# A change to a kernel

A Trainium2 kernel in raw Bass. Each change is traced through the code before it is run; then its result is given, and at the end why.

## The inputs

From the reference program:

~~~python
D_MODEL = 1024
BATCH = 1
SEQ = 512
DEPTH = 1
DEC_BATCH = 1
DEC_SEQ = 32
PAST_LEN = 128
CHUNK = 64
WINDOW = 128
WIN_CHUNKS = WINDOW // CHUNK
BAND = (WIN_CHUNKS + 1) * CHUNK
D_MIX = D_MODEL
HEAD_DIM = 64
N_HEADS = 8
N_KV_HEADS = 2
GQA_GROUP = N_HEADS // N_KV_HEADS
D_ATTN = N_HEADS * HEAD_DIM
D_KV = N_KV_HEADS * HEAD_DIM
D_CONV = D_MIX - D_ATTN
CONV_WIDTH = 3
D_FF = 2816
D_PLE = 256
RMS_EPS = 1e-6
ATTN_SCALE = HEAD_DIM ** -0.5
Q_END = D_ATTN
K_END = Q_END + D_KV
V_END = K_END + D_KV
B_END = V_END + D_CONV
C_END = B_END + D_CONV
D_IN = C_END + D_CONV
kernel_name = 'hymba_swa_sink_shortconv_macaron_ple_step'
_drawn_inputs = setup_inputs
def setup_inputs(seed: int = 0) -> dict:
    key = jax.random.key(seed)
    ks = iter(jax.random.split(key, 40))
    nrm = lambda shape, scale=1.0: jax.random.normal(next(ks), shape, jnp.float32) * scale
    gain = lambda dim: 1.0 + nrm((DEPTH, dim), 0.01)
    return {
        'x_prompt': nrm((BATCH, SEQ, D_MODEL)),
        'x_sample': nrm((DEC_BATCH, DEC_SEQ, D_MODEL)),
        'cache_attn_k': nrm((DEPTH, DEC_BATCH, WINDOW, N_KV_HEADS, HEAD_DIM)),
        'cache_attn_v': nrm((DEPTH, DEC_BATCH, WINDOW, N_KV_HEADS, HEAD_DIM)),
        'cache_conv': nrm((DEPTH, DEC_BATCH, CONV_WIDTH - 1, D_CONV)),
        'p_prompt': nrm((DEPTH, BATCH, SEQ, D_PLE)),
        'p_sample': nrm((DEPTH, DEC_BATCH, DEC_SEQ, D_PLE)),
        'norm_ffn1_pre': gain(D_MODEL),
        'w_ffn1_gate_up': nrm((DEPTH, D_MODEL, 2 * D_FF), D_MODEL ** -0.5),
        'w_ffn1_down': nrm((DEPTH, D_FF, D_MODEL), D_FF ** -0.5),
        'norm_ffn1_post': gain(D_MODEL),
        'norm_mix_pre': gain(D_MODEL),
        'w_in': nrm((DEPTH, D_MODEL, D_IN), D_MODEL ** -0.5),
        'conv_w': nrm((DEPTH, CONV_WIDTH, D_CONV), CONV_WIDTH ** -0.5),
        'attn_sinks': nrm((DEPTH, N_HEADS), 0.5),
        'norm_attn_out': gain(D_ATTN),
        'norm_conv_out': gain(D_CONV),
        'w_out': nrm((DEPTH, D_MIX, D_MODEL), D_MIX ** -0.5),
        'norm_mix_post': gain(D_MODEL),
        'norm_ffn2_pre': gain(D_MODEL),
        'w_ffn2_gate_up': nrm((DEPTH, D_MODEL, 2 * D_FF), D_MODEL ** -0.5),
        'w_ffn2_down': nrm((DEPTH, D_FF, D_MODEL), D_FF ** -0.5),
        'norm_ffn2_post': gain(D_MODEL),
        'norm_ple_pre': gain(D_MODEL),
        'w_ple_gate': nrm((DEPTH, D_MODEL, D_MODEL), D_MODEL ** -0.5),
        'w_ple_proj': nrm((DEPTH, D_PLE, D_MODEL), D_PLE ** -0.5),
        'norm_ple_post': gain(D_MODEL),
    }
def setup_inputs(seed=0):
    import zlib
    import numpy as np
    out = dict(_drawn_inputs(seed))
    spreads = {}
    factors = {'norm_ffn1_pre': 5.996,
     'norm_ffn1_post': 8.0,
     'norm_mix_pre': 3.765,
     'attn_sinks': 64.0,
     'norm_attn_out': 198.06,
     'norm_conv_out': 198.196,
     'norm_mix_post': 46.658,
     'norm_ffn2_pre': 197.291,
     'norm_ffn2_post': 200.0,
     'norm_ple_pre': 171.639,
     'norm_ple_post': 200.0,
     'cache_conv': 4.669}
    for name, (base, spread) in spreads.items():
        noise = np.random.default_rng([zlib.crc32(name.encode()), seed]).standard_normal(out[name].shape)
        drawn = base * np.exp(spread * noise) if base else spread * noise
        out[name] = __import__('jax').numpy.asarray(drawn.astype(out[name].dtype))
    for name, factor in factors.items():
        out[name] = (out[name] * factor).astype(out[name].dtype)
    return out
~~~

## The kernel

This version passes the check below. Parts that the changes do not touch are left out, as marked.

~~~python
from contextlib import ExitStack
import concourse.bass as bass
from concourse import mybir
F32 = mybir.dt.float32
F32R = mybir.dt.float32r
ALU = mybir.AluOpType
ACT = mybir.ActivationFunctionType
AX_X = mybir.AxisListType.X
P = 128
SLOTS = 4
MAXK = 11
A, B = 0, 1
def encoder_layer(nc, t):
    SEQ, D = t["x_prompt"].shape[1:]
    DEC = t["x_sample"].shape[1]
    T = SEQ + DEC
    HT = T // 2
    KD = D // P
    FF = t["w_ffn1_down"].shape[1]
    KF = FF // P
    WINDOW = t["cache_attn_k"].shape[2]
    KP = t["p_prompt"].shape[3] // P
    DA = t["norm_attn_out"].shape[1]
    KA = DA // P
    CHUNK, DH = 64, 64
# ... lines 26 to 28 left out
    TB = SEQ - HT
    XT = SEQ // P + 1
    VE = DA + 2 * P
    assert KF == 2 * MAXK and KD + KP <= MAXK and WINDOW == P and D == 2 * DA and KD == 8 and KA == 4
    MIX = ["k", "v", "q0", "q1", "q2", "q3", "c0", "x0", "c1", "x1", "b0", "b1",
# ... lines 34 to 41 left out
    for name, n, un, kt in STAGES:
        C0[name], U0[name] = chunks, units
        chunks, units = chunks + n, units + un
# ... lines 45 to 49 left out
    DOWN_GROUPS = KD // 2
    LEAD = 3
    slot_of = [(c + (2 if c >= C0["mix"] + MIX.index("b2") else 0)) % SLOTS for c in range(NCHUNK)]
    before = [max([b for b in range(c) if slot_of[b] == slot_of[c]], default=None) for c in range(NCHUNK)]
# ... lines 54 to 61 left out
    PAIRS = [(i, h) for g in range(0, NCL, 2) for h in (0, 1) for i in range(g, min(g + 2, NCL))]
# ... lines 63 to 67 left out
    BLOCK = {1: (0, 0), 2: (0, 1), 7: (1, 2), 5: (1, 3), 6: (2, 4), 3: (2, 5), 4: (3, 6)}
# ... lines 69 to 81 left out
    FFN = {"up1": 0, "down1": 0, "up2": 1, "down2": 1}
# ... lines 83 to 86 left out
    SUM0 = {"start": 0, "down1": 2, "mix": 6, "out": 10, "down2": 14, "ple": 18}
# ... lines 88 to 90 left out
    TASKS = [(c, p) for p in range(2) for c in range(NCH)] + [("sample", 0)]
    NTASK = len(TASKS)
    MIX_ATTN0 = 10
    ctx = ExitStack()
    with ctx:
# ... lines 96 to 106 left out
        rpre = sb("rpre", [P, 2, HT])
# ... lines 108 to 118 left out
        X_LO = WEIGHTS + 2 * SLOTS * MAXK * P * 4
# ... lines 120 to 127 left out
        y_down = at(X_LO, ("y_down", [P, KD, T], F32))
# ... lines 129 to 145 left out
        zq, cv, cinp, ac, zk, rs, den = at(
# ... lines 147 to 149 left out
        (m_hi, zv, v_band, probs, probs_t, k_cache, v_cache, k_new, k_own, v_own, conv_rows, conv_new, rmix, ssm,
         sinks, sink, nsink, mx, nm, se, es) = at(
# ... lines 152 to 156 left out
             ("rmix", [P, 2, HT], F32), ("ssm", [P, 4, HT], F32),
             ("sinks", [P, 8], F32), ("sink", [P, 3, 2], F32), ("nsink", [P, 3, 2], F32),
             ("mx", [P, 2, 2], F32), ("nm", [P, 2, 2], F32), ("se", [P, 2, 2], F32), ("es", [P, 2, 2], F32))
        y_out = at(UPPER + 20 * TILE, ("y_out", [P, KD, T], F32))
        pT_hi, pT_lo, y_ple, p_tok, out_tok, y_gain, rms_tok, rstd_tok = at(
            LOWER, ("pT_hi", [P, 2 * KP, T], F32R), ("pT_lo", [P, 2 * KP, T], F32R), ("y_ple", [P, KD, T], F32),
            ("p_tok", [P, XT, T], F32), ("out_tok", [P, XT, D], F32), ("y_gain", [P, KD, T], F32),
# ... lines 164 to 170 stand in the diff
            if stage_of[c][:2] != "up":
                return w_split[:, slot_of[c], part, 0:width_of[c], :]
            return w_up3[:, part] if slot_of[c] == 3 else w_up[:, slot_of[c], part]
        def x_high(ci, k, h):
            t, k = (x_hi_up, k) if ci in (0, 2) else (x_hi_a, k) if k < KD - 2 else (x_hi_b, k - (KD - 2))
            return t[:, k, h * HT:(h + 1) * HT]
        def x_low(ci, k, h):
            return (x_lo_up if ci in (0, 2) else x_lo)[:, k, h * HT:(h + 1) * HT]
# ... lines 179 to 202 left out
        x_in = [sem(f"x_in{i}") for i in range(XT)]
# ... lines 204 to 207 left out
        first_squared, squared, summed, sum_done = sem("first_squared"), sem("squared"), sem("summed"), sem("sum_done")
        rooted, inverted = sem("rooted"), sem("inverted")
# ... lines 210 to 227 left out
        scored, max_made, neg_max, sink_arg = sem("scored"), sem("max_made"), sem("neg_max"), sem("sink_arg")
        exp_made, den_made, den_inv, probs_ready = sem("exp_made"), sem("den_made"), sem("den_inv"), sem("probs_ready")
        turned_p, probs_turned, pv_done, attn_ready = sem("turned_p"), sem("probs_turned"), sem("pv_done"), sem("attn_ready")
        m_scaled, m_hi_made, m_ready = sem("m_scaled"), sem("m_hi_made"), sem("m_ready")
        p_turned, p_hi_made, p_ready = sem("p_turned"), sem("p_hi_made"), sem("p_ready")
# ... lines 233 to 235 left out
        MIX_UNITS = [(m, h) for g in range(0, len(MIX), 4) for h in (A, B)
# ... lines 237 to 242 left out
        def task_keys(d):
            c = TASKS[d][0]
            return WINDOW + DEC if c == "sample" else min(c + 1, 3) * CHUNK
# ... lines 246 to 294 left out
        def psum(n):
            return bank[:, n % 4, 0:HT]
        def half(tile, k, h):
            return tile[:, k, h * HT:(h + 1) * HT]
        def gain(name, k):
# ... lines 300 to 306 stand in the diff
            return P if tt < XT - 1 else DEC
        def out_banks(tt):
            return (misc[:, 0:2], misc[:, 2:4], misc[:, 0:2], misc[:, 2:4], bank[:, 0:2])[tt]
        TOKEN_SUMS = [((0, 1), misc[:, 3]), ((2, 3, 4), bank[:, 3])]
        def sum_place(n):
            return 2 * (n % 2) if SUM0["mix"] <= n < SUM0["out"] else SUM_HALF[n]
        def sum_bank(n):
            return misc[:, sum_place(n), 0:HT]
        block = ctx.enter_context(nc.Block())
        @block.sync
        def _(sp):
# ... lines 318 to 341 left out
            def load_short(cs):
                for c in cs:
                    wait_raw(c)
                    for dst, src in chunk_loads(c):
                        sp.dma_start(dst, src).then_inc(w_loaded[slot_of[c]], 16)
            def load_gains():
                rows = "a (k p) -> (a k) p"
                for name in ("norm_ffn1_post", "norm_mix_pre", "norm_mix_post", "norm_ffn2_pre", "norm_ffn2_post",
                             "norm_ple_pre", "norm_ple_post"):
                    sp.dma_start(g_rows[COL[name]:COL[name] + KD, :], t[name].rearrange(rows, p=P)).then_inc(g_in, 16)
                for name, n, src in (("norm_conv_out", KA, t["norm_conv_out"].rearrange(rows, p=P)),
                                     ("conv_w", 3 * KA, t["conv_w"].rearrange("a j (k p) -> (a j k) p", p=P)),
                                     ("cache_conv", 2 * KA, t["cache_conv"].rearrange("a b j (k p) -> (a b j k) p", p=P))):
                    sp.dma_start(g_rows[COL[name]:COL[name] + n, :], src).then_inc(g_in, 16)
# ... lines 356 to 365 left out
            sp.dma_start(x_tok[0:DEC, XT - 1, :], t["x_sample"][0]).then_inc(x_in[XT - 1], 16)
            for s, d in (("up1", "down1"), ("up2", "down2")):
# ... lines 368 to 374 left out
                if s == "up1":
                    mix, flat, rows = C0["mix"], "a b w g d -> (a b w) (g d)", "a b j (k p) -> (a b j k) p"
                    load_short(range(mix, mix + SLOTS))
                    sp.wait_ge(unit_done, U0["mix"])
                    for name, dst in (("k", k_cache), ("v", v_cache)):
                        sp.dma_start(dst[:], t[f"cache_attn_{name}"][0, 0].rearrange("w g d -> w (g d)")).then_inc(cache_in, 16)
# ... lines 381 to 396 left out
            sp.dma_start(p_tok[0:DEC, XT - 1, 0:KP * P], t["p_sample"][0, 0]).then_inc(p_in, 16)
            load_short(range(C0["ple"] + SLOTS, NCHUNK))
            for tt in range(XT):
                dst = t["y_prompt"][0, tt * P:(tt + 1) * P, :] if tt < XT - 1 else t["y_sample"][0]
                for part in range(2):
                    cols = slice(part * D // 2, (part + 1) * D // 2)
                    sp.wait_ge(out_made, 2 * tt + part + 1)
                    sp.dma_start(dst[:, cols], out_tok[0:token_tile(tt), tt, cols]).then_inc(stored, 16)
            sp.wait_ge(stored, 16 * 2 * XT)
            sp.wait_ge(state_moved, 16 * 2)
        @block.gpsimd
        def _(pool):
# ... lines 409 to 414 left out
            def add(s, dst, first, i=0, per=0):
# ... lines 416 to 419 left out
                if first:
                    nc.gpsimd.tensor_copy(dst, sq[:, s % 2, :]).then_inc(summed, 1)
                else:
                    pool.wait_ge(summed, i * per + s)
                    nc.gpsimd.tensor_tensor(dst, dst, sq[:, s % 2, :], ALU.add).then_inc(summed, 1)
# ... lines 425 to 453 left out
            last_group(groups(SQ0["down1"], 2, DOWN_GROUPS), 2)
            pool.wait_ge(unit_done, U0["mix"])
# ... lines 456 to 466 left out
            last_group(groups(SQ0["down2"], 2, DOWN_GROUPS), 2)
# ... lines 468 to 471 left out
        def _(act):
# ... lines 473 to 485 left out
            def root(n, size):
                act.wait_ge(sum_done, n + 1)
                nc.scalar.activation(sum_bank(n), sum_bank(n), ACT.Sqrt, bias=eps[:], scale=1.0 / size)\
                    .then_inc(rooted, 1)
            def high(ci, k, h):
# ... lines 491 to 582 left out
            def evacuate(u, y_tile, s, i=0):
                act.wait_ge(unit_done, i * 4 + (u + 1))
                square(psum(u), s, i, 4).then_inc(squared, 1)
                nc.scalar.activation(y_tile, psum(u), ACT.Copy).then_inc(y_ready, 1)
# ... lines 587 to 595 left out
            def p_hi(n):
                act.wait_ge(p_turned, n + 1)
                for dst, src in p_parts(pT_hi, n):
                    i = nc.scalar.activation(dst, src, ACT.Copy)
                i.then_inc(p_hi_made, 1)
            def last_group(c, step, ci, s_a, n0, with_p=False):
                step(A, 0), step(A, 1)
# ... lines 603 to 614 stand in the diff
                root(n0 + 2, D)
            def up_stage(n, s, d, ci, s_b, n_pre):
                c0 = C0[s]
                chain(ci, B, s_b, {} if ci else {2: lambda: root(0, D)})
                up_gate(s, 0)
                up_gate(s, 1)
                root(n_pre, D)
# ... lines 622 to 644 left out
            def down_stage(s, ci):
                g0, s0, n0, last, n = C0[s], SQ0[s], SUM0[s], DOWN_GROUPS - 1, FFN[s]
                for g in range(H_EARLY, len(H_GROUPS)):
                    hidden_hi(n, A, g)
                split_hi(g0 + 2), split_hi(g0 + 3)
                for g in range(len(H_GROUPS)):
                    hidden_hi(n, B, g)
                def step(i):
                    return lambda h, j: evacuate(U0[s] + 2 * h + j, half(y_down, i * 2 + j, h), s0 + 2 * h + j, i)
                group(g0, step(0))
                with act.Fori(1, last) as i:
                    group(g0, step(i), i)
                sl = s0 + 4 * last
                def last_step(h, j):
                    evacuate(U0[s] + 4 * last + 2 * h + j, half(y_down, 2 * last + j, h), sl + h * (2 + KD) + j)
                last_group(g0 + 4 * last, last_step, ci, sl + 2, n0, s == "down2")
# ... lines 661 to 664 left out
            for k in range(KD):
                if k % 2:
                    act.wait_ge(x_turned, k + 1)
                    nc.scalar.activation(r[:, k, 0:SEQ], misc[:, k % 4, :], ACT.Copy).then_inc(r_loaded_act, 1)
# ... lines 669 to 676 left out
            up_stage(0, "up1", "down1", 0, KD, 1)
            down_stage("down1", 1)
            def mix_first():
                chain(1, B, SQ0["mix"] - KD)
                root(SUM0["down1"] + 3, D)
            def softmax_exp(d):
# ... lines 683 to 689 stand in the diff
            def copy_probs(d):
                act.wait_ge(turned_p, d + 1)
                segs = segments(d)
                for n, (_, rows, place, _) in enumerate(segs):
                    a = nc.scalar.activation(
                        probs_t[0:rows, d % 2, 2 * place:2 * place + 2, :],
                        bT[0:rows, 2 * place * P:(2 * place + 2) * P].rearrange("p (g q) -> p g q", g=2), ACT.Copy)
                a.then_inc(probs_turned, 1)
            def mix_squares(first, last):
                for j in range(first, last):
                    n, k = MIX_SQUARES[j]
                    h, kind = divmod(n, 2)
                    if kind:
                        act.wait_ge(z_ready, MIX_UNITS.index((f"b{k}", h)) + 1)
                    else:
                        act.wait_ge(attn_ready, TASKS_A if h == A else NTASK)
                    square(half(ac, kind * KA + k, h), SQ0["mix"] + j).then_inc(squared, 1)
# ... lines 707 to 720 left out
            nc.scalar.activation(v_band[:, 0:4, :], bS.rearrange("p (m c) -> p m c", m=4), ACT.Copy).then_inc(band_ready, 1)
            act.wait_ge(turned_v, 2)
            nc.scalar.activation(v_band[:, 4:7, :], bT[:, 0:3 * P].rearrange("p (m c) -> p m c", m=3), ACT.Copy)
            nc.scalar.activation(v_band[0:CHUNK, 7, :], bT[0:CHUNK, 3 * P:4 * P], ACT.Copy).then_inc(band_ready, 1)
# ... lines 725 to 728 left out
            nc.scalar.activation(k_own[:], bS[0:DEC, 3 * P:4 * P], ACT.Copy).then_inc(band_ready, 1)
# ... lines 730 to 757 left out
            nc.scalar.activation(conv_new[:], bT[0:4 * KA, 0:P], ACT.Copy).then_inc(conv_out, 1)
# ... lines 759 to 802 left out
            def token_roots(k):
                act.wait_ge(sum_done, SUM0["ple"] + k + 1)
                tiles, columns = TOKEN_SUMS[k]
                whole = [tt for tt in tiles if tt < XT - 1]
                i = nc.scalar.activation(rms_tok[:, whole[0]:whole[-1] + 1], columns[:, 0:len(whole)], ACT.Sqrt,
                                         bias=eps[:], scale=1.0 / D)
                if XT - 1 in tiles:
                    i = nc.scalar.activation(rms_tok[0:DEC, XT - 1:XT], columns[0:DEC, len(whole):len(whole) + 1],
                                             ACT.Sqrt, bias=eps[0:DEC], scale=1.0 / D)
                i.then_inc(tok_rooted, 1)
            ple_gate(0)
            chain(3, B, SQ0["ple"] - KD)
# ... lines 815 to 822 stand in the diff
                    token_roots(0)
                if g == 2 * DOWN_GROUPS - 1:
                    nc.scalar.activation(rms_tok[:, XT:XT + 1], eps[:], ACT.Sqrt)
# ... lines 826 to 834 left out
        def _(dve):
# ... lines 836 to 839 left out
            def invert(n, dst):
                dve.wait_ge(rooted, n + 1)
                nc.vector.reciprocal(dst, sum_bank(n)).then_inc(inverted, 1)
                dve.wait_ge(inverted, n + 1)
            def chain_r(ci, h, y, n, after={}):
                post, e0 = CHAIN[ci][0], 16 * (ci - 1) + 8 * h
                def scale(k):
                    nc.vector.tensor_tensor(half(y, k, h), sum_bank(n), half(y, k, h), ALU.mult).then_inc(y_scaled, 1)
                invert(n, sum_bank(n))
                scale(0)
                for k in range(KD):
                    if k + 1 < KD:
                        scale(k + 1)
                    dve.wait_ge(y_scaled, e0 + k + 1)
                    nc.vector.scalar_tensor_tensor(half(r, k, h), half(y, k, h), gain(post, k), half(r, k, h),
                                                   ALU.mult, ALU.add).then_inc(r_ready, 1)
                    if k in after:
                        after[k]()
            def chain_lo(ci, h, ks=range(KD)):
                for k in ks:
                    dve.wait_ge(x_hi_made, 16 * ci + 8 * h + k + 1)
                    nc.vector.scalar_tensor_tensor(x_low(ci, k, h), half(r, k, h), gain(CHAIN[ci][1], k),
                                                   x_high(ci, k, h).bitcast(F32), ALU.mult, ALU.subtract)\
                        .then_inc(x_ready, 1)
# ... lines 864 to 884 left out
            def token_block(n, i):
                dst, a, b, op = ((4, t_raw[:, 0], x12[:], ALU.subtract), (3, x12[:], t_raw[:, 5], ALU.subtract),
# ... lines 887 to 890 left out
                nc.vector.tensor_tensor(t_raw[:, dst], a, b, op).then_inc(t_made[n], 1)
# ... lines 892 to 1026 left out
            def p_lo(n):
                dve.wait_ge(p_hi_made, n + 1)
                for (dst, src), (hi, _) in zip(p_parts(pT_lo, n), p_parts(pT_hi, n)):
                    i = nc.vector.tensor_tensor(dst, src, hi.bitcast(F32), ALU.subtract)
                i.then_inc(p_ready, 1)
            def last_group(c, ci, y, n0, with_p=False):
                def splits():
# ... lines 1034 to 1045 stand in the diff
                if ci == 2:
                    chain_lo(ci, A)
                elif not with_p:
                    chain_lo(ci, A, range(KD // 2, KD))
            def down_stage(s, ci):
                g0, last, n = C0[s], DOWN_GROUPS - 1, FFN[s]
                for g in range(H_EARLY, len(H_GROUPS)):
                    hidden_lo(n, A, g)
                split_lo(g0 + 2), split_lo(g0 + 3)
                for g in range(len(H_GROUPS)):
                    hidden_lo(n, B, g)
                second_half(g0)
                with dve.Fori(1, last) as i:
                    second_half(g0, None, i)
                last_group(g0 + 4 * last, ci, y_down, SUM0[s], s == "down2")
            def rest_of_gains():
                rest = slice(KD, nrows)
                dve.wait_ge(turned_g, 2)
                nc.vector.tensor_copy(gT[:, rest], misc[:, 2, rest]).then_inc(g_made, 1)
# ... lines 1065 to 1077 left out
            for k in range(0, KD, 2):
                dve.wait_ge(x_turned, k + 1)
                nc.vector.tensor_copy(r[:, k, 0:SEQ], misc[:, k % 4, :]).then_inc(r_loaded, 1)
# ... lines 1081 to 1097 left out
            def evacuate(v):
                (tile, h), u = MIX_UNITS[v], U0["mix"] + v
# ... lines 1100 to 1102 left out
                if kind == "v":
                    nc.vector.tensor_tensor(zv[:, h * HT:(h + 1) * HT], ps, scale, ALU.mult).then_inc(z_ready, 1)
                    return
                if kind == "q":
# ... lines 1107 to 1115 left out
                    for a, b, dst in pieces:
                        src, by = ps[:, a:b], scale[:, a:b]
                        if len(dst.shape) == 3:
                            src, by = (z.rearrange("p (c n) -> p c n", n=CHUNK) for z in (src, by))
# ... lines 1120 to 1123 left out
                if kind in "xb":
# ... lines 1125 to 1127 left out
                    dve.wait_ge(z_part, count["part"])
                if kind == "x":
                    dve.wait_ge(z_ready, MIX_UNITS.index((f"c{j}", h)) + 1)
                if kind == "b":
                    dve.wait_ge(conv_step, count[f"cv{j}{h}"])
                for n, (a, b) in enumerate(ranges):
# ... lines 1134 to 1141 left out
                    if kind == "x":
                        dst = cinp[:, j, token + pad:token + pad + b - a]
                        i = nc.vector.tensor_tensor(dst, dst, tmp[:, a:b], ALU.mult)
                    if kind == "b":
                        src = cv[:, j, token + pad - 2:token + pad - 2 + b - a]
                        i = nc.vector.tensor_tensor(ac[:, KA + j, token:token + b - a], src, tmp[:, a:b], ALU.mult)
                i.then_inc(z_ready, 1)
                if kind == "x":
# ... lines 1150 to 1153 left out
                    dst = cv[:, j, a:a + n]
                    for tap in range(3):
                        src, w = cinp[:, j, a + tap:a + tap + n], gain("conv_w", tap * KA + j)
                        if tap == 0:
                            i = nc.vector.tensor_scalar(dst, src, w, None, ALU.mult)
                        else:
                            dve.wait_ge(conv_step, count["conv"])
                            i = nc.vector.scalar_tensor_tensor(dst, src, w, dst, ALU.mult, ALU.add)
                        i.then_inc(conv_step, 1)
                        count["conv"] += 1
# ... lines 1164 to 1171 stand in the diff
                    .then_inc(neg_max, 1)
                dve.wait_ge(neg_max, d + 1)
                nc.vector.tensor_tensor(se[:, b, :], sink[:, p, :], nm[:, b, :], ALU.add).then_inc(sink_arg, 1)
            def softmax_scale(d):
                b, n = d % 2, task_keys(d)
                dve.wait_ge(exp_made, d + 1)
# ... lines 1178 to 1185 left out
            def attention_out(d):
                c, p = TASKS[d]
                dve.wait_ge(pv_done, d + 1)
                if c == "sample":
                    dst = ac[:, 0:KA, SEQ:T]
                else:
                    dst = ac[:, 2 * p:2 * p + 2, c * CHUNK:(c + 1) * CHUNK]
                nc.vector.tensor_copy(dst, bO[:, 0:P].rearrange("p (t n) -> p t n", n=dst.shape[2]))\
                    .then_inc(attn_ready, 1)
            def mix_scale(n):
                h, kind = divmod(n, 2)
                invert(SUM0["mix"] + n, rmix[:, kind, :])
                for k in range(KA):
                    src = half(ac, kind * KA + k, h)
                    nc.vector.tensor_tensor(src, src, rmix[:, kind, :], ALU.mult).then_inc(m_scaled, 1)
# ... lines 1201 to 1208 left out
            def sinks_by_row():
                dve.wait_ge(sink_in, 16)
                for e in range(2):
                    rows = slice(e * DH, (e + 1) * DH)
# ... lines 1213 to 1215 left out
                for q in range(4):
                    rows = slice(q * DEC, (q + 1) * DEC)
                    nc.vector.tensor_copy(sink[rows, 2, :], sinks[rows, q:8:4]).then_inc(sinks_made, 1)
                dve.wait_ge(sinks_made, 6)
                nc.vector.tensor_scalar(nsink[:], sink[:], -1.0, None, ALU.mult).then_inc(sinks_made, 1)
                dve.wait_ge(sinks_made, 7)
            c0 = C0["mix"]
# ... lines 1223 to 1235 stand in the diff
                if v < 8 and v >= 4:
                    split_lo(c0 + SLOTS + v % 4)
                if v > 8 and (v - 1) % 8 >= 4 and v <= 32:
                    split_lo(c0 + SLOTS + 4 * ((v - 1) // 8) + (v - 1) % 4)
                if v == 32:
                    for s, at in enumerate((SEQ, T + 2)):
# ... lines 1242 to 1271 left out
            def ple_mul(g):
                i, h = PLE_UNITS[g]
                for m in range(2):
                    u = U0["ple"] + 4 * g + 2 + m
                    dve.wait_ge(gate_act, PAIR0["ple"] + 2 * g + m + 1)
                    dve.wait_ge(unit_done, u + 1)
                    nc.vector.tensor_tensor(half(y_ple, 2 * i + m, h), psum(u), tG[:, m, :], ALU.mult).then_inc(h_made, 1)
# ... lines 1279 to 1288 left out
            def finish(tt):
# ... lines 1290 to 1292 left out
                for part in range(2):
                    out = out_tok[0:n, tt, part * D // 2:(part + 1) * D // 2]
                    nc.vector.scalar_tensor_tensor(out, out_banks(tt)[0:n, part, :], rstd_tok[0:n, tt:tt + 1], out,
# ... lines 1296 to 1303 stand in the diff
            invert(SUM0["down2"] + 3, rpre[:, B, :])
            for g in range(2, 2 * DOWN_GROUPS):
                ple_gate(g)
                ple_mul(g)
# ... lines 1308 to 1317 left out
        def _(pe):
            def product(u, tiles, hooks=None, marks=None):
                n = len(tiles)
                for k, (c, kk, hi, lo) in enumerate(tiles):
# ... lines 1322 to 1326 left out
                    mm = nc.tensor.matmul(psum(u), wl, hi, start=False, stop=(k == n - 1))
                    if marks and k in marks:
                        mm.then_inc(marks[k], 1)
                mm.then_inc(unit_done, 1)
            def all_sums(n, size=None):
                pe.wait_ge(summed, SUMMED[n])
                last = [m for m in range(n) if sum_place(m) == sum_place(n)]
# ... lines 1334 to 1341 stand in the diff
                for k in ks:
                    wait(k)
                    if k in hooks:
                        hooks[k]()
                    for u, c, ready in pair:
                        if k == 0:
                            ready()
                        for part in (0, 1):
                            nc.tensor.matmul(psum(u), chunk_part(c, part)[:, k, :], high(k, h),
                                             start=(k == 0 and part == 0), stop=False)
            def lo_pass(u, c, low, h, wait=None):
                for k in range(KD):
                    if wait:
                        wait(k)
# ... lines 1356 to 1369 stand in the diff
                    if n in hooks_lo:
                        hooks_lo[n]()
            def x_tiles(ci, c, h):
# ... lines 1373 to 1383 left out
            def seven(n, s):
                for j, p in SEVEN:
                    split, place = BLOCK[p]
# ... lines 1387 to 1408 left out
                    for k in range(4):
# ... lines 1410 to 1413 left out
                        mm = nc.tensor.matmul(out, lo[:, k, :], x_h, start=False, stop=(k == 3), skip_group_check=True)
                    mm.then_inc(product_done[n], 1)
            def up_stage(n, s, ci, hooks_hi, second, n_pre, after_b=lambda: None):
                for h in (A, B):
                    units = [(U0[s] + 2 * p + m, C0[s] + 2 * PAIRS[p][0] + m, lambda p=p, m=m: up_ready(s, p, m))
                             for p in (2 * h, 2 * h + 1) for m in range(2)]
                    if h == A:
# ... lines 1421 to 1427 stand in the diff
                    for m in range(2):
                        up_ready(s, p, m)
                        product(U0[s] + 2 * p + m, x_tiles(ci, C0[s] + 2 * PAIRS[p][0] + m, PAIRS[p][1]))
# ... lines 1431 to 1452 left out
            def down_stage(s, n, hooks_b):
                last = DOWN_GROUPS - 1
                down_group(s, 0, n)
                with pe.Fori(1, last) as i:
                    down_group(s, i, n)
                down_group(s, last, n, hooks_b)
            def turn(dst, src, n=P):
                return nc.tensor.transpose(dst, src, ident[0:n, 0:n])
            pe.wait_ge(consts, 4)
            pe.wait_ge(g_first_in, 16)
            turn(bank[:, 0, 0:KD], g_rows[0:KD, :], KD).then_inc(turned_g, 1)
            for k in range(KD):
                if k >= 4:
                    pe.wait_ge(r_loaded_act if k % 2 else r_loaded, (k - 4) // 2 + 1)
                for i in range(XT - 1):
                    if k == 0:
                        pe.wait_ge(x_in[i], 16)
                    tr = turn(misc[:, k % 4, i * P:(i + 1) * P], x_tok[:, i, k * P:(k + 1) * P])
                tr.then_inc(x_turned, 1)
            pe.wait_ge(x_in[XT - 1], 16)
            for k in range(KD):
                tr = turn(bank[:, 3, k * DEC:(k + 1) * DEC], x_tok[0:DEC, XT - 1, k * P:(k + 1) * P], DEC)
            tr.then_inc(x_turned, 1)
            def turn_gains():
                pe.wait_ge(g_in, 16 * 12)
                turn(misc[:, 2, 0:nrows], g_rows[:], nrows).then_inc(turned_g, 1)
# ... lines 1479 to 1497 stand in the diff
                if d:
                    pe.wait_ge(probs_turned, d)
                for first, rows, place, _ in segments(d):
                    for g in range(2):
                        at = (2 * place + g) * P
                        tr = turn(bT[0:rows, at:at + P], probs[:, d % 2, g, first:first + rows])
                tr.then_inc(turned_p, 1)
            def weigh(d):
                pe.wait_ge(probs_turned, d + 1)
# ... lines 1507 to 1514 stand in the diff
                mm.then_inc(pv_done, 1)
            def turn_kv(part):
                if part == 0:
                    pe.wait_ge(z_ready, 8)
                    for m in range(4):
                        tr = turn(bS[:, m * P:(m + 1) * P], zv[:, m * CHUNK:m * CHUNK + P])
                    tr.then_inc(turned_v, 1)
                    for m in range(4, 7):
                        tr = turn(bT[:, (m - 4) * P:(m - 3) * P], zv[:, m * CHUNK:m * CHUNK + P])
                    turn(bT[0:CHUNK, 3 * P:4 * P], zv[:, 7 * CHUNK:SEQ]).then_inc(turned_v, 1)
                else:
# ... lines 1526 to 1530 left out
                    turn(bS[0:DEC, 3 * P:4 * P], zk[:, SEQ + WINDOW:SEQ + WINDOW + DEC]).then_inc(turned_v, 1)
            def mix_ready(v):
                tile, h = MIX_UNITS[v]
                if h == A:
                    pe.wait_ge(lo_made, split_no[C0["mix"] + MIX.index(tile)])
                if v < 4:
                    pe.wait_ge(y_ready, Y0["down1"] + 2 * KD - 3 + v)
                else:
                    pe.wait_ge(z_ready, v - 3)
# ... lines 1540 to 1548 stand in the diff
                if v in (8, 9):
                    turn_kv(v - 8)
                d = v - MIX_ATTN0
# ... lines 1552 to 1564 stand in the diff
                    pe.wait_ge(rows_made, 1)
                    pe.wait_ge(probs_turned, NTASK)
                    turn(bT[0:4 * KA, 0:P], conv_rows[:].rearrange("p s r k -> p (s r k)")).then_inc(conv_turned, 1)
            def out_ready(v):
                if v % 8 < 4:
                    pe.wait_ge(lo_made, split_no[C0["out"] + v // 8 * 4 + v % 4])
                if v < 4:
                    pe.wait_ge(z_ready, len(MIX_UNITS) - 3 + v)
# ... lines 1573 to 1577 left out
            for v in range(2 * KD):
                i, h, pos = v // 8, v % 8 // 4, v % 4
                if i == 0 and pos == 0:
                    units = [(U0["out"] + w, C0["out"] + w % 4, lambda w=w: out_ready(w)) for w in range(v, v + 4)]
                    hooks = {6: lambda: all_sums(SUM0["mix"] + 3)} if h == A else {}
                    hi_pass(units[0:2], m_high, h, lambda k: pe.wait_ge(m_hi_made, 8 * h + k + 1), hooks)
                    hi_pass(units[2:4], m_high, h, lambda k: None)
                    for n, (u, c, _) in enumerate(units):
                        lo_pass(u, c, lambda k, h: half(m_lo, k, h), h, None if n else lambda k: pe.wait_ge(
                            m_ready, 8 * h + k + 1))
                if i:
                    out_ready(v)
                    c = C0["out"] + 4 + pos
                    product(U0["out"] + v, [(c, k, half(m_hi, k, h), half(m_lo, k, h)) for k in range(KD)],
                            {6: lambda: all_sums(n1)} if v == 12 else None)
            up_stage(1, "up2", 2, {}, {0: lambda: all_sums(n1 + 1), 2: lambda: all_sums(n1 + 2)}, n1 + 3)
            def turn_p(part):
                pe.wait_ge(p_in, 32)
                if part < KP:
                    for i in range(XT - 1):
# ... lines 1598 to 1610 stand in the diff
                if h == A and pos < 2:
                    pe.wait_ge(lo_made, split_no[C0["ple"] + 2 * i + pos])
                if v < 4:
                    pe.wait_ge(y_ready, Y0["down2"] + 2 * KD - 3 + v)
                else:
                    pe.wait_ge(g_scaled if pos < 2 else h_made, PAIR0["ple"] + 2 * (g - 1) + pos % 2 + 1)
            def turn_r(tt):
                n = token_tile(tt)
                if tt == 0:
                    pe.wait_ge(p_ready, KP + 1)
                else:
                    pe.wait_ge(r_tok_made, tt)
                pe.wait_ge(r_ready, 16 * 3)
                for k in range(KD):
                    tr = turn(misc[0:n, 2 + k // 4, k % 4 * P:(k % 4 + 1) * P], r[:, k, tt * P:tt * P + n])
                tr.then_inc(r_turned, 1)
            def turn_y(tt, ks):
                n, last = token_tile(tt), ks[-1] == KD - 1
                if ks[0] == 0:
                    if tt == 1:
                        pe.wait_ge(r_tok_made, XT)
# ... lines 1632 to 1637 left out
                for k in ks:
                    tr = turn(out_banks(tt)[0:n, k // 4, k % 4 * P:(k % 4 + 1) * P], y_gain[:, k, tt * P:tt * P + n])
                if last:
                    tr.then_inc(y_turned, 1)
            def token_sums(k):
                pe.wait_ge(summed, SUMMED[SUM0["ple"] + k])
                if k == 0:
                    pe.wait_ge(r_tok_made, XT)
# ... lines 1646 to 1648 left out
                for c, tt in enumerate(tiles):
                    n = token_tile(tt)
                    mm = nc.tensor.matmul(columns[0:n, c:c + 1], ssq[:].rearrange("p h t -> p (h t)")[:, tt * P:tt * P + n],
                                          ones[:, 0:1], start=True, stop=True)
                mm.then_inc(sum_done, 1)
            for g, (i, h) in enumerate(PLE_UNITS):
# ... lines 1655 to 1662 stand in the diff
                    for m, (u, c, ready) in enumerate(gates):
                        ready()
                        product(u, x_tiles(3, c, h),
# ... lines 1666 to 1672 stand in the diff
                if g == 7:
                    turn_y(2, range(KD - 2)), turn_y(3, range(KD - 2))
                for m in range(2):
                    v, c = 4 * g + 2 + m, C0["ple"] + 2 * i + m
                    ple_ready(v)
                    product(U0["ple"] + v, [(c, KD + k, pT_hi[:, 2 * k + h, 0:HT], pT_lo[:, 2 * k + h, 0:HT])
                                            for k in range(KP)])
# ... lines 1680 to 1707 left out
~~~

## The check

Each version is built for the chip and then run in the instruction-level simulator with its race detector on. The run must end, and the outputs must be finite and agree with the reference within bounds. A version can fail by a data race, a semaphore race, a deadlock, NaN or inf, wrong values, a read of memory that it has not written, or a refusal by the build. The simulator fills memory that was never written with NaN and refuses most reads of bytes that still belong to an earlier tile. The race detector takes semaphore waits and drains, with what follows from them, as order. Queue order serves between TensorE's matmuls and transposes, except in the row-tile case below; on another engine it does not order a compute instruction's write after an earlier compute instruction's read, whatever the distance. It also counts as data races, when nothing orders them, two engines on one PSUM bank and 32-partition quadrant, reads included; two matmuls from different row tiles of one tiling mode into one bank and quadrant; and two Pool instructions in which different Q7 cores both read or both write the same 16 partitions, the cores being counted from each operand's start partition. A wait on an engine's compute instruction covers its earlier compute instructions. Most reads of SBUF or PSUM bytes last written under another tensor's name are refused, padding included.

## Change 1, to the kernel above

~~~diff
--- before.py
+++ after.py
@@ -164,7 +164,9 @@
             ("rms_tok", [P, XT + 1], F32), ("rstd_tok", [P, XT], F32))
         bank = ctx.enter_context(nc.psum_tensor("bank", [P, 4, 512], F32))
         misc = ctx.enter_context(nc.psum_tensor("misc", [P, 4, 512], F32))
-        bO, bS, bT = misc[:, 1, :], misc[:, 2, :], misc[:, 3, :]
+        bO, bS, bT = misc[:, 2, :], misc[:, 2, :], misc[:, 3, :]
+        scores_at = misc[:, 0:2, 0:3 * CHUNK]
+        p_rest = misc[:, 1, 3 * P:3 * P + KP * DEC]
         def chunk_raw(c):
             return (raw_up if stage_of[c][:2] == "up" else raw)[:, slot_of[c], 0:width_of[c], :]
         def chunk_part(c, part):
@@ -300,7 +302,7 @@
             return gT[:, COL[name] + k:COL[name] + k + 1]
         def p_parts(dst, n):
             if n == KP:
-                src = misc[:, 2, 0:KP * DEC].rearrange("p (k n) -> p k n", k=KP)
+                src = p_rest.rearrange("p (k n) -> p k n", k=KP)
                 return [(dst[:].rearrange("p (k h) t -> p h k t", h=2)[:, B, :, TB:HT], src)]
             return [(dst[:, 2 * n, 0:HT], misc[:, 2 + n, 0:HT]), (dst[:, 2 * n + 1, 0:TB], misc[:, 2 + n, HT:SEQ])]
         def token_tile(tt):
@@ -603,12 +605,10 @@
                 root(n0, D)
                 split_hi(c + SLOTS)
                 chain(ci, A, s_a, {3: lambda: split_hi(c + SLOTS + 1)})
-                if with_p:
-                    p_hi(0), p_hi(1)
                 step(B, 0)
                 split_hi(c + SLOTS + 2)
                 if with_p:
-                    p_hi(2)
+                    p_hi(0), p_hi(1), p_hi(2)
                 step(B, 1)
                 split_hi(c + SLOTS + 3)
                 root(n0 + 1, D)
@@ -683,7 +683,7 @@
                 b, n = d % 2, task_keys(d)
                 act.wait_ge(neg_max, d + 1)
                 for g in range(2):
-                    nc.scalar.activation(probs[:, b, g, 0:n], bS[:, g * 192:g * 192 + n], ACT.Exp,
+                    nc.scalar.activation(probs[:, b, g, 0:n], scores_at[:, g, 0:n], ACT.Exp,
                                          bias=nm[:, b, g:g + 1], scale=SCALE, accum_out=rs[:, b, g:g + 1])
                 act.wait_ge(sink_arg, d + 1)
                 nc.scalar.activation(es[:, b, :], se[:, b, :], ACT.Exp).then_inc(exp_made, 1)
@@ -815,8 +815,8 @@
             ple_square(0)
             ple_gate(1)
             ple_square(1)
+            root(SUM0["down2"] + 3, D)
             copy_r(0)
-            root(SUM0["down2"] + 3, D)
             for g in range(2, 2 * DOWN_GROUPS):
                 ple_gate(g)
                 if g == 6:
@@ -1034,12 +1034,11 @@
                     split_lo(c + SLOTS), split_lo(c + SLOTS + 1)
                 chain_r(ci, A, y, n0, {3: splits} if ci == 2 else {KD - 1: splits})
                 if with_p:
-                    p_lo(0), p_lo(1)
                     chain_lo(ci, A, range(0, KD // 2))
                 split_lo(c + SLOTS + 2)
                 if with_p:
-                    p_lo(2)
                     chain_lo(ci, A, range(KD // 2, KD))
+                    p_lo(0), p_lo(1), p_lo(2)
                 elif ci != 2:
                     chain_lo(ci, A, range(0, KD // 2))
                 split_lo(c + SLOTS + 3)
@@ -1164,8 +1163,8 @@
                     count[f"cv{j}{h}"] = count["conv"]
             def softmax_max(d):
                 b, n, p = d % 2, task_keys(d), 2 if TASKS[d][0] == "sample" else TASKS[d][1]
-                dve.wait_ge(scored, 2 * d + 2)
-                nc.vector.reduce_max(mx[:, b, :], bS[:, 0:384].rearrange("p (g s) -> p g s", g=2)[:, :, 0:n], AX_X)\
+                dve.wait_ge(scored, d + 1)
+                nc.vector.reduce_max(mx[:, b, :], scores_at[:, :, 0:n], AX_X)\
                     .then_inc(max_made, 1)
                 dve.wait_ge(max_made, d + 1)
                 nc.vector.scalar_tensor_tensor(nm[:, b, :], mx[:, b, :], -SCALE, nsink[:, p, :], ALU.mult, ALU.min)\
@@ -1223,13 +1222,12 @@
             chain_r(1, B, y_down, SUM0["down1"] + 1, {1: lambda: invert(SUM0["down1"] + 2, rpre[:, A, :]),
                                                       2: lambda: evacuate(0), 3: lambda: evacuate(1),
                                                       5: lambda: (evacuate(2), evacuate(3))})
-            for v in range(3, len(MIX_UNITS)):
+            chain_lo(1, B)
+            invert(SUM0["down1"] + 3, rpre[:, B, :])
+            for v in range(4, len(MIX_UNITS)):
                 d = v - MIX_ATTN0
-                if v > 3:
-                    evacuate(v)
-                if v == 3:
-                    chain_lo(1, B)
-                    invert(SUM0["down1"] + 3, rpre[:, B, :])
+                evacuate(v)
+                if v == 8:
                     sinks_by_row()
                 if 0 <= d < NTASK:
                     softmax_max(d)
@@ -1296,8 +1294,7 @@
                                                    ALU.mult, ALU.add).then_inc(out_made, 1)
             invert(SUM0["down2"] + 1, rpre[:, A, :])
             ple_gate(0)
-            chain_r(3, B, y_down, SUM0["down2"] + 2)
-            ple_mul(0)
+            chain_r(3, B, y_down, SUM0["down2"] + 2, {2: lambda: ple_mul(0)})
             ple_gate(1)
             chain_lo(3, B)
             ple_mul(1)
@@ -1334,8 +1331,10 @@
                 if last:
                     pe.wait_ge(inverted, last[-1] + 1)
                 k = n - SUM0["mix"]
+                if k == 0:
+                    pe.wait_ge(exp_made, NTASK)
                 if k == 1:
-                    pe.wait_ge(exp_made, NTASK)
+                    pe.wait_ge(attn_ready, NTASK)
                 src = ssm[:, k, :] if 0 <= k < 4 else ssq[:, SUM_HALF[n], :]
                 nc.tensor.matmul(sum_bank(n), ones[:], src, start=True, stop=True).then_inc(sum_done, 1)
             def hi_pass(pair, high, h, wait, hooks={}, ks=range(KD)):
@@ -1356,14 +1355,15 @@
                     mm = nc.tensor.matmul(psum(u), chunk_part(c, 0)[:, k, :], low(k, h),
                                           start=False, stop=(k == KD - 1))
                 mm.then_inc(unit_done, 1)
-            def first_units(units, ci, h, hooks_hi={}, hooks_lo={}, second={}, lead=KD):
+            def first_units(units, ci, h, hooks_hi={}, hooks_lo={}, second={}, lead=KD, between=lambda: None):
                 def high(k, h):
                     return x_high(ci, k, h)
                 def arrived(k):
                     pe.wait_ge(x_hi_made, 16 * ci + 8 * h + k + 1)
                 hi_pass(units[0:2], high, h, arrived, hooks_hi, range(0, lead))
                 hi_pass(units[2:4], high, h, lambda k: None, second, range(0, lead))
-                hi_pass(units, high, h, arrived, {**hooks_hi, **second}, range(lead, KD))
+                hi_pass(units, high, h, arrived, {}, range(lead, KD))
+                between()
                 for n, (u, c, _) in enumerate(units):
                     lo_pass(u, c, lambda k, h: x_low(ci, k, h), h,
                             None if n else lambda k: pe.wait_ge(x_ready, 16 * ci + 8 * h + k + 1))
@@ -1421,7 +1421,7 @@
                         first_units(units, ci, A, hooks_hi, {}, second)
                     else:
                         if ci:
-                            first_units(units, ci, B, {}, {1: lambda: all_sums(n_pre)}, {}, LEAD)
+                            first_units(units, ci, B, lead=LEAD, between=lambda: all_sums(n_pre))
                         else:
                             first_units(units, ci, B, {2: lambda: all_sums(n_pre)}, {0: after_b})
                 for p in range(4, 2 * NCL):
@@ -1479,19 +1479,20 @@
             up_stage(0, "up1", 0, {}, {2: lambda: all_sums(0)}, 1, turn_gains)
             n0 = SUM0["down1"]
             down_stage("down1", 0, {0: {5: lambda: all_sums(n0)}})
-            def scores(d, g):
+            def scores(d):
                 c, p = TASKS[d]
-                if g:
-                    pe.wait_ge(scored, 2 * d + 1)
-                elif d:
+                if d:
                     pe.wait_ge(exp_made, d)
-                rows = slice(g * DH, (g + 1) * DH)
-                if c == "sample":
-                    q, keys = zq[rows, KA * SEQ:KA * T], zk[rows, SEQ:SEQ + WINDOW + DEC]
                 else:
-                    q = zq[rows, (2 * c + p) * P:(2 * c + p + 1) * P]
-                    keys = zk[rows, max(c - 2, 0) * CHUNK:(c + 1) * CHUNK]
-                mm = nc.tensor.matmul(bS[:, g * 192:g * 192 + task_keys(d)], q, keys, start=True, stop=True)
+                    pe.wait_ge(inverted, SUM0["mix"])
+                for g in range(2):
+                    rows = slice(g * DH, (g + 1) * DH)
+                    if c == "sample":
+                        q, keys = zq[rows, KA * SEQ:KA * T], zk[rows, SEQ:SEQ + WINDOW + DEC]
+                    else:
+                        q = zq[rows, (2 * c + p) * P:(2 * c + p + 1) * P]
+                        keys = zk[rows, max(c - 2, 0) * CHUNK:(c + 1) * CHUNK]
+                    mm = nc.tensor.matmul(scores_at[:, g, 0:task_keys(d)], q, keys, start=True, stop=True)
                 mm.then_inc(scored, 1)
             def turn_probs(d):
                 pe.wait_ge(probs_ready, d + 1)
@@ -1507,8 +1508,8 @@
                 if d:
                     pe.wait_ge(attn_ready, d)
                 segs = segments(d)
-                for g in range(2):
-                    for n, (_, rows, place, values) in enumerate(segs):
+                for n, (_, rows, place, values) in enumerate(segs):
+                    for g in range(2):
                         mm = nc.tensor.matmul(bO[g * DH:(g + 1) * DH, 0:P], values[:, g * DH:(g + 1) * DH],
                                               probs_t[0:rows, d % 2, 2 * place + g, :],
                                               start=(n == 0), stop=(n == len(segs) - 1))
@@ -1540,9 +1541,9 @@
             for h in (A, B):
                 units = [(U0["mix"] + v, C0["mix"] + v % 4, lambda v=v: mix_ready(v)) for v in range(4 * h, 4 * h + 4)]
                 if h == A:
-                    first_units(units, 1, A, {5: lambda: (all_sums(n0 + 1), all_sums(n0 + 2))})
+                    first_units(units, 1, A, second={0: lambda: (all_sums(n0 + 1), all_sums(n0 + 2))})
                 else:
-                    first_units(units, 1, B, {}, {1: lambda: all_sums(n0 + 3)}, {}, LEAD)
+                    first_units(units, 1, B, lead=LEAD, between=lambda: all_sums(n0 + 3))
             for v, (tile, h) in list(enumerate(MIX_UNITS))[8:]:
                 mix_ready(v)
                 product(U0["mix"] + v, x_tiles(1, C0["mix"] + MIX.index(tile), h))
@@ -1552,13 +1553,11 @@
                 if d == 0:
                     pe.wait_ge(band_ready, 3)
                 if 0 <= d < NTASK:
-                    scores(d, 0)
+                    scores(d)
                 if 1 <= d <= NTASK:
                     turn_probs(d - 1)
                 if 2 <= d < NTASK + 2:
                     weigh(d - 2)
-                if 0 <= d < NTASK:
-                    scores(d, 1)
                 if v in (30, 34, 35):
                     all_sums(SUM0["mix"] + (30, 34, 35).index(v))
                 if v == 33:
@@ -1598,13 +1597,11 @@
                         tr = turn(misc[:, 2 + part, i * P:(i + 1) * P], p_tok[:, i, part * P:(part + 1) * P])
                     tr.then_inc(p_turned, 1)
                     return
-                pe.wait_ge(p_ready, 1)
                 for k in range(KP):
-                    tr = turn(misc[:, 2, k * DEC:(k + 1) * DEC], p_tok[0:DEC, XT - 1, k * P:(k + 1) * P], DEC)
+                    tr = turn(p_rest[:, k * DEC:(k + 1) * DEC], p_tok[0:DEC, XT - 1, k * P:(k + 1) * P], DEC)
                 tr.then_inc(p_turned, 1)
             n2 = SUM0["down2"]
-            down_stage("down2", 1, {0: {5: lambda: all_sums(n2), 20: lambda: (turn_p(0), turn_p(1))},
-                                        1: {13: lambda: turn_p(2)}})
+            down_stage("down2", 1, {0: {5: lambda: all_sums(n2), 20: lambda: (turn_p(0), turn_p(1), turn_p(2))}})
             def ple_ready(v):
                 g, pos = divmod(v, 4)
                 i, h = PLE_UNITS[g]
@@ -1655,8 +1652,10 @@
                 gates = [(U0["ple"] + 4 * g + m, C0["ple"] + 2 * i + m, lambda v=4 * g + m: ple_ready(v)) for m in range(2)]
                 if i == 0:
                     hi_pass(gates, lambda k, h: x_high(3, k, h), h, lambda k: pe.wait_ge(x_hi_made, 48 + 8 * h + k + 1),
-                            {2: lambda: all_sums(n2 + 1), 6: lambda: all_sums(n2 + 2)} if h == A else
-                            {2: lambda: all_sums(n2 + 3)})
+                            {2: lambda: all_sums(n2 + 1), 6: lambda: all_sums(n2 + 2)} if h == A else {})
+                    if h == B:
+                        turn_r(0)
+                        all_sums(n2 + 3)
                     for n, (u, c, _) in enumerate(gates):
                         lo_pass(u, c, lambda k, h: x_low(3, k, h), h, None if n else lambda k: pe.wait_ge(x_ready, 48 + 8 * h + k + 1))
                 else:
@@ -1666,7 +1665,7 @@
                                 {6: lambda: token_sums(0)} if g == 6 and m else None)
                 if g == 0:
                     pe.wait_ge(p_ready, KP + 1)
-                if 1 <= g <= XT:
+                if 2 <= g <= XT:
                     turn_r(g - 1)
                 if g == 6:
                     turn_y(0, range(KD)), turn_y(1, range(KD))
~~~

### Trace

1. The hunks in order.
- `bO` moves from `misc` bank 1 to bank 2, beside `bS`. `scores_at` is new on banks 0 and 1. `p_rest` is new at bank 1, columns 384 to 447.
- `p_parts(.., KP)` reads `p_rest` instead of bank 2.
- ACT `last_group`: all three `p_hi` now sit between step(B,0) and step(B,1).
- `softmax_exp` reads `scores_at`.
- `root(SUM0["down2"] + 3)` moves ahead of `copy_r(0)`.
- DVE `last_group`: all three `p_lo` come after the whole of `chain_lo(ci, A)`.
- `softmax_max` waits `scored` at d+1.
- The DVE mix loop starts at 4, with `sinks_by_row` at v == 8.
- `ple_mul(0)` moves inside `chain_r(3, B)` at k = 2.
- `all_sums` gains waits for k == 0 and k == 1.
- `first_units` gains `between`, used by the B halves of `up2` and of the mix.
- `scores` covers both g, and `weigh` swaps its loops.
- The mix sums move to `second`.
- `turn_p(2)` joins hook 20 and loses `p_ready`.
- `turn_r(0)` and `all_sums(n2 + 3)` follow the hi pass of the B gates; the later `turn_r` calls start at g = 2.

2. Do the scores collide with sums? For n = 6..9 `sum_place` gives banks 0, 2, 0, 2. At d = 0 PE waits `inverted` at 6, so sums 0 to 5 have been inverted. DVE runs `chain_r(1, B)` and its `sum_bank` reads before `invert(SUM0["down1"] + 3)`, so that wait covers them. NTASK is 2*8+1 = 17. Sum 6 (v = 30) writes bank 0 after `exp_made` 17, which also follows the max reads, since the exp waits on `neg_max`. This closes with the new `if k == 0` wait.

3. Is the merged `scores` legal? g = 0 uses rows 0 to 63 into bank 0, and g = 1 uses rows 64 to 127 into bank 1. The two row tiles write different banks, so no wait between them is needed. The widest task has 160 columns, and the view holds 192. For d > 0, `exp_made` at d covers both ACT reads of task d-1 and, through `neg_max`, the DVE max. `scored` now gains one per task, which matches d+1.

4. Does `bO` in bank 2 meet `bS`? The `bS` users printed are `turn_kv` at v = 8 and 9 and ACT's band copies. PE waits `band_ready` 3 at d = 0, before `weigh(0)` at d = 2. Sum 7 in bank 2 waits `attn_ready` 17, and sum 9 waits for sum 7's inversion. In `weigh`, g = 0 and g = 1 write different quadrants, so a start flag in one does not clear the other's bits, as the Trainium skill's PSUM page has it for quadrants. Swapping the loops is harmless.

5. Can the mix hooks deadlock? Sums 3 and 4 now come after the first pair's hi pass for A. That pass needs all eight A values of `x_hi_made`, and ACT's `chain(ci, A)` precedes `root(n0 + 1)`. For B, `between` needs eight B highs and units 6 and 7, hence `evacuate(2)` and `evacuate(3)` at k = 5 of `chain_r`. Those wait on A units that PE finished before starting B. ACT reaches `root(5)` after `chain(1, B)`. No cycle is seen. `sinks_by_row` at v = 8 still precedes `softmax_max(0)` at v = 10.

6. Now bank 1 and `p_rest`. KP = 2 and DEC = 32 give 64 columns, inside the bank. The writer is `turn_p(2)` in hook 20 of the last `down2` group. The readers are ACT `p_hi(2)` (after `p_turned` 3) and DVE `p_lo(2)`, whose `src` is the same PSUM slice: `nc.vector.tensor_tensor(dst, src, hi.bitcast(F32), ALU.subtract)`. One PSUM input is legal. The question is which instruction next writes bank 1.

7. `SUM_HALF` is left out, but `ssq` is read as `ssq[:, SUM_HALF[n], :]` and flattened by `"p h t -> p (h t)"` into token order, so its index is the half and `sum_place` outside the mix is 0 for A and 1 for B. With SUM0["down2"] = 14, the uses name the halves: 15 goes to `rpre[:, A, :]`, 16 drives `chain_r(3, B, ...)`, and 17 goes to `rpre[:, B, :]`. Sum 16 therefore writes `misc[:, 1, 0:272]`, the bank that holds `p_rest`.

8. Where is sum 16 issued? In the PLE gate hi pass for (0, A): `6: lambda: all_sums(n2 + 2)`. Before it PE has these waits:
- `ple_ready(0)` and `ple_ready(1)`: `lo_made` for the first two PLE chunks, and `y_ready`.
- `x_hi_made` at 48+7.
- For sum 15, `summed` and `inverted` 15.
- For sum 16, `summed` and, with the last place-1 sum being 13, `inverted` 14.
The `p_ready` wait at `if g == 0: pe.wait_ge(p_ready, KP + 1)` comes only after these passes.

9. Does any of those cover `p_lo(2)`? DVE order in `last_group` is: `invert(14)` at the head of `chain_r`; splits of the first two PLE chunks at k = 7; `chain_lo` for 0 to 3; `split_lo` of the third chunk; `chain_lo` for 4 to 7; `p_lo(0), p_lo(1), p_lo(2)`; `split_lo` of the fourth chunk. The `lo_made` wait reaches only the first two splits, and `inverted` 15 only the head of `chain_r`. `y_ready` and `x_hi_made` are ACT's. `summed` 16 comes through Pool from ACT's step(B, ..) squares. ACT issues `p_hi(2)` before step(B,1), so ACT's own read is covered, but ACT's printed steps do not wait for `p_ready`. Pool's `last_group` body is not printed, but its sums rest on `squared`, which is ACT's.

10. Could `x_ready` help? The lo passes of the gates wait for it, but they follow the whole hi pass, sum 16 included. It also counts `chain_lo(A)`, which precedes `p_lo`. So nothing printed orders DVE's read of bank 1 (columns 384 to 447, all 128 partitions) before PE's write of bank 1 (columns 0 to 271, all quadrants). Disjoint columns do not save it: the Trainium skill's PSUM page says two engines on one bank and quadrant collide whether or not the bytes differ. Formerly `p_lo(2)` read bank 2, apart from the sums.

11. Remaining places. `turn_p(0)` and `turn_p(1)` use banks 2 and 3; `turn_r(0)` writes those after `p_ready` 3. `turn_r(0)` waits `r_ready` 48, so `chain_r(3, B)`'s reads of `sum_bank(16)` finish before sum 17 rewrites bank 1. `ple_mul(0)` at k = 2 waits on g = 0 units, which need only A values and `p_ready`. ACT's `root(17)` before `copy_r(0)` breaks a cycle rather than making one, since PE issues sum 17 before it needs `r_tok_made` for `turn_r(1)`.

12. Weighing: the attention moves are guarded by `inverted`, `exp_made` and `attn_ready`, and the reordered hooks show no cycle. The new `p_rest` in bank 1 is guarded for ACT only. DVE's `p_lo(2)` is unordered with the matmul of sum 16. The forecast is a data race on PSUM bank 1, reported by the detector in the PLE opening. The residual doubt is the hidden `SUM_HALF` and Pool body.

Verdict before the run: it fails with a data race (chance of passing: 17 in 100).

### Result

The version failed with a data race.

~~~text
PsumBankConflict: PSUM bank conflict (core 0): PE WRITE(misc) and the earlier DVE READ(misc) both use PSUM bank 5, partitions 0-31, and nothing orders them: the earlier instruction is DVE instruction #980 and engine PE is only synchronized with DVE instructions through #966.
Prior Instruction I-5413 : DVE TensorTensor wait:S[p_hi_made]>=3 out=[dt.float32r@pT_lo_set+784:[[2176, 128], [1088, 2], [1, 32]]] in=[dt.float32@misc_set+896:[[2048, 128], [1, 64]], dt.float32@pT_hi_set+784:[[2176, 128], [1088, 2], [1, 32]]] op=AluOpType.subtract  update:S[p_ready]++1
Current Instruction I-13497 :  PE Matmult wait:S[inverted]>=14 out=[dt.float32@misc_set+512:[[2048, 128], [1, 272]]] in=[dt.float32@ssq_set+272:[[544, 128], [1, 272]], dt.float32@ones_set:[[128, 128], [1, 128]]] start_tensor_calc=True stop_tensor_calc=True tile_size=(128, 128) tile_position=(0, 0)  update:S[sum_done]++1
~~~

## Trying a fix

Steps 8 to 10 already find this fault. I-5413, DVE #980, is `p_lo(2)`; I-13497 is sum 16, waiting `inverted` 14; PE knows DVE only through #966. PE needs `p_ready` at `KP + 1` before sum 16. Waiting in hook 6 keeps `p_rest` in bank 1.

~~~diff
--- before.py
+++ after.py
@@ -1653,5 +1653,6 @@
                 if i == 0:
                     hi_pass(gates, lambda k, h: x_high(3, k, h), h, lambda k: pe.wait_ge(x_hi_made, 48 + 8 * h + k + 1),
-                            {2: lambda: all_sums(n2 + 1), 6: lambda: all_sums(n2 + 2)} if h == A else {})
+                            {2: lambda: all_sums(n2 + 1),
+                             6: lambda: (pe.wait_ge(p_ready, KP + 1), all_sums(n2 + 2))} if h == A else {})
                     if h == B:
                         turn_r(0)
~~~

`p_ready` reaches 3 only after `p_lo(2)`, which itself follows `p_hi(2)`, so both reads of bank 1 precede sum 16. No cycle appears: `p_lo` precedes every printed DVE wait for sums 15 and 16, and all three `turn_p` calls precede the PLE gates. The run stopped at sum 16, so later moves stay untested: `ple_mul(0)` inside `chain_r(3, B)`, whose `y_ple` sits at a hidden address, and the early `turn_r(0)`. Chance of passing: 80 in 100.

The patched version passed the check.

The run confirms that the wait in hook 6 clears the race and that later moves, `ple_mul(0)` inside `chain_r(3, B)` and the early `turn_r(0)` included, meet no fault; no hunk was tested alone, nor was the patched version run on a chip. The patch cures the fault and undoes no line. It makes the later `if g == 0` wait redundant.

## Why change 1 failed

The deciding rule is in the Trainium skill's PSUM page and in the check: two engines on one bank and quadrant must be ordered, even at disjoint columns.

The original kernel kept the transposes of `turn_p(2)` in bank 2, away from sum 16, so the late `p_ready` wait was enough there. On a chip the same overlap would raise `PSUM_COLLISION` and could corrupt the read; whether timing brings it about is not run.

The trace in hindsight. The forecast was right. Steps 6 to 10 decided it, and they hold.

Step 7 inferred the left-out `SUM_HALF`; the message's output offset 512 and `ssq` offset 272 settle it as half B. Step 9's doubt about the unprinted Pool body is settled by "only synchronized with DVE instructions through #966". Steps 4 and 5 leaned on partly hidden mix code; the patched version keeps those parts and passes.

One figure in step 3 is false: `task_keys` gives `min(c + 1, 3) * CHUNK`, which is 192 columns from the third chunk on, so the widest task has 192 columns, not 160. It fills the 192-column view exactly, and the conclusion stands. Step 11's claim that the `root(17)` move "breaks a cycle" is not shown by the printed code, in which PE issues `turn_r(0)` and sum 17 before it needs `r_tok_made` for `turn_r(1)`; only the claim that the move makes no cycle is supported. Step 11 is also wrong that the g = 0 units "need only A values and `p_ready`": PE issues sum 16, of half B, before they finish, and `ple_ready` makes them wait for `y_ready`. These waits close no cycle, as the patched version runs to the end.

To carry over. When a PSUM temporary moves to another bank, find every access by another engine to the same bank and quadrants, reads included, and check that waits or drains, directly or through others, order each such pair. A wait that covers the ACT reader does not by itself cover the DVE one.
